# Reordering of the setup phase: transposed-tile evacuation, the adaLN modulation and the first token group's affine and hi/lo split across the Scalar, Vector and Tensor engines

A Trainium2 kernel in raw Bass, reviewed for correctness before it was run.

## The reference

~~~python
import math
import jax, jax.numpy as jnp
from jax import lax
import numpy as np
D_MODEL = 1024
BATCH = 1
SEQ = 1024
DEPTH = 1
HEAD_DIM = 64
MIX_WIDTH = D_MODEL
A_WIDTH = MIX_WIDTH // 2
A_Q_HEADS = A_WIDTH // HEAD_DIM
A_KV_HEADS = A_Q_HEADS // 4
A_GROUP = A_Q_HEADS // A_KV_HEADS
A_KV_WIDTH = A_KV_HEADS * HEAD_DIM
WINDOW = 128
BLOCK = 128
SPAN = BLOCK + 2 * WINDOW
B_WIDTH = MIX_WIDTH - A_WIDTH
B_HEADS = B_WIDTH // (2 * HEAD_DIM)
B_VDIM = 2 * HEAD_DIM
ROPE_THETA = 10000.0
EPS = 1e-6
SCALE = 1.0 / math.sqrt(HEAD_DIM)
NEG = -1e30
IN_SIZES = (A_WIDTH, A_KV_WIDTH, A_KV_WIDTH, A_WIDTH, B_WIDTH, B_WIDTH, B_WIDTH, B_WIDTH)
IN_WIDTH = sum(IN_SIZES)
IN_SPLITS = tuple(int(v) for v in np.cumsum(IN_SIZES)[:-1])
kernel_name = "hymba_swa_sink_diffattn_adaln_encoder"
def _lambda_init(layer_idx):
    return 0.8 - 0.6 * math.exp(-0.3 * layer_idx)
def _rmsnorm(x, gain):
    xf = x.astype(jnp.float32)
    y = xf * lax.rsqrt(jnp.mean(xf * xf, axis=-1, keepdims=True) + EPS)
    return (y * gain.astype(jnp.float32)).astype(x.dtype)
def _rope_tables(positions):
    inv_freq = 1.0 / (ROPE_THETA ** (jnp.arange(0, HEAD_DIM, 2, dtype=jnp.float32) / HEAD_DIM))
    ang = positions.astype(jnp.float32)[..., None] * inv_freq
    ang = jnp.concatenate([ang, ang], axis=-1)
    return jnp.cos(ang), jnp.sin(ang)
def _rope(x, cos, sin):
    shape = cos.shape[:2] + (1,) * (x.ndim - 3) + (HEAD_DIM,)
    cos = cos.reshape(shape)
    sin = sin.reshape(shape)
    xf = x.astype(jnp.float32)
    x1, x2 = jnp.split(xf, 2, axis=-1)
    rot = jnp.concatenate([-x2, x1], axis=-1)
    return (xf * cos + rot * sin).astype(x.dtype)
def _windowed_gqa_sink(q, k, v, sink):
    B, S = q.shape[0], q.shape[1]
    nblk = S // BLOCK
    kp = jnp.pad(k, ((0, 0), (WINDOW, WINDOW), (0, 0), (0, 0)))
    vp = jnp.pad(v, ((0, 0), (WINDOW, WINDOW), (0, 0), (0, 0)))
    qblocks = jnp.moveaxis(q.reshape(B, nblk, BLOCK, A_KV_HEADS, A_GROUP, HEAD_DIM), 1, 0)
    sink_f = sink.astype(jnp.float32)[None, :, :, None, None]
    def one_block(args):
        i, qb = args
        start = i * BLOCK
        kb = lax.dynamic_slice_in_dim(kp, start, SPAN, axis=1)
        vb = lax.dynamic_slice_in_dim(vp, start, SPAN, axis=1)
        s = jnp.einsum('bqkgd,bjkd->bkgqj', qb, kb).astype(jnp.float32) * SCALE
        qpos = start + jnp.arange(BLOCK)
        kpos = start - WINDOW + jnp.arange(SPAN)
        valid = (kpos[None, :] >= 0) & (kpos[None, :] < S) & (jnp.abs(qpos[:, None] - kpos[None, :]) <= WINDOW)
        s = jnp.where(valid, s, NEG)
        m = jnp.maximum(jnp.max(s, axis=-1, keepdims=True), sink_f)
        p = jnp.exp(s - m)
        p = p / (jnp.sum(p, axis=-1, keepdims=True) + jnp.exp(sink_f - m))
        return jnp.einsum('bkgqj,bjkd->bqkgd', p.astype(vb.dtype), vb)
    o = lax.map(one_block, (jnp.arange(nblk), qblocks))
    return jnp.moveaxis(o, 0, 1).reshape(B, S, A_WIDTH)
def _diff_attention(q, k, v, lam, subln_gain, lambda_init):
    B, S = q.shape[0], q.shape[1]
    nblk = S // BLOCK
    qblocks = jnp.moveaxis(q.reshape(B, nblk, BLOCK, B_HEADS, 2, HEAD_DIM), 1, 0)
    def one_block(qb):
        s = jnp.einsum('bqhcd,bjhcd->bhcqj', qb, k).astype(jnp.float32) * SCALE
        p = jax.nn.softmax(s, axis=-1)
        attn = p[:, :, 0] - lam * p[:, :, 1]
        return jnp.einsum('bhqj,bjhe->bqhe', attn.astype(v.dtype), v)
    o = lax.map(one_block, qblocks)
    o = jnp.moveaxis(o, 0, 1).reshape(B, S, B_HEADS, B_VDIM)
    o = _rmsnorm(o, subln_gain) * (1.0 - lambda_init)
    return o.reshape(B, S, B_WIDTH)
def _layer(x, c, cos, sin, w_ada, b_ada, norm_gain, w_in, q_norm_a, k_norm_a, sink_a,
           q_norm_b, k_norm_b, lambda_q1, lambda_k1, lambda_q2, lambda_k2, subln_gain, w_out,
           lambda_init):
    B, S, _ = x.shape
    mod = jax.nn.silu(c) @ w_ada + b_ada
    shift, scale, gate = jnp.split(mod, 3, axis=-1)
    h = _rmsnorm(x, norm_gain) * (1.0 + scale[:, None, :]) + shift[:, None, :]
    proj = h @ w_in
    qa, ka, va, ga, qb, kb, vb, gb = jnp.split(proj, IN_SPLITS, axis=-1)
    qa = _rope(_rmsnorm(qa.reshape(B, S, A_KV_HEADS, A_GROUP, HEAD_DIM), q_norm_a), cos, sin)
    ka = _rope(_rmsnorm(ka.reshape(B, S, A_KV_HEADS, HEAD_DIM), k_norm_a), cos, sin)
    va = va.reshape(B, S, A_KV_HEADS, HEAD_DIM)
    ya = _windowed_gqa_sink(qa, ka, va, sink_a.reshape(A_KV_HEADS, A_GROUP))
    qb = _rope(_rmsnorm(qb.reshape(B, S, B_HEADS, 2, HEAD_DIM), q_norm_b), cos, sin)
    kb = _rope(_rmsnorm(kb.reshape(B, S, B_HEADS, 2, HEAD_DIM), k_norm_b), cos, sin)
    vb = vb.reshape(B, S, B_HEADS, B_VDIM)
    f32 = jnp.float32
    lam = (jnp.exp(jnp.sum(lambda_q1.astype(f32) * lambda_k1.astype(f32)))
           - jnp.exp(jnp.sum(lambda_q2.astype(f32) * lambda_k2.astype(f32))) + lambda_init)
    yb = _diff_attention(qb, kb, vb, lam, subln_gain, lambda_init)
    y = jnp.concatenate([ya * jax.nn.silu(ga), yb * jax.nn.silu(gb)], axis=-1) @ w_out
    return x + gate[:, None, :] * y
def setup_inputs(seed: int = 0) -> dict:
    key = jax.random.key(seed)
    ks = jax.random.split(key, 20)
    f32 = jnp.float32
    nrm = lambda k, shape, s: jax.random.normal(k, shape, f32) * s
    L = DEPTH
    return {
        "x": nrm(ks[0], (BATCH, SEQ, D_MODEL), 1.0),
        "c": nrm(ks[1], (BATCH, D_MODEL), 1.0),
        "positions": (jnp.arange(SEQ, dtype=jnp.int32)[None, :]
                      + jax.random.randint(ks[2], (BATCH, 1), 0, 4096, dtype=jnp.int32)),
        "w_ada": nrm(ks[3], (L, D_MODEL, 3 * D_MODEL), D_MODEL ** -0.5),
        "b_ada": nrm(ks[4], (L, 3 * D_MODEL), 0.02),
        "norm_gain": 1.0 + nrm(ks[5], (L, D_MODEL), 0.05),
        "w_in": nrm(ks[6], (L, D_MODEL, IN_WIDTH), D_MODEL ** -0.5),
        "q_norm_a": 1.0 + nrm(ks[7], (L, HEAD_DIM), 0.05),
        "k_norm_a": 1.0 + nrm(ks[8], (L, HEAD_DIM), 0.05),
        "sink_a": nrm(ks[9], (L, A_Q_HEADS), 0.5),
        "q_norm_b": 1.0 + nrm(ks[10], (L, HEAD_DIM), 0.05),
        "k_norm_b": 1.0 + nrm(ks[11], (L, HEAD_DIM), 0.05),
        "lambda_q1": nrm(ks[12], (L, HEAD_DIM), 0.1),
        "lambda_k1": nrm(ks[13], (L, HEAD_DIM), 0.1),
        "lambda_q2": nrm(ks[14], (L, HEAD_DIM), 0.1),
        "lambda_k2": nrm(ks[15], (L, HEAD_DIM), 0.1),
        "subln_gain": 1.0 + nrm(ks[16], (L, B_VDIM), 0.05),
        "w_out": nrm(ks[17], (L, MIX_WIDTH, D_MODEL), MIX_WIDTH ** -0.5),
    }
def reference(x, c, positions, w_ada, b_ada, norm_gain, w_in, q_norm_a, k_norm_a, sink_a,
              q_norm_b, k_norm_b, lambda_q1, lambda_k1, lambda_q2, lambda_k2, subln_gain, w_out):
    cos, sin = _rope_tables(positions)
    h = x
    for l in range(DEPTH):
        h = _layer(h, c, cos, sin, w_ada[l], b_ada[l], norm_gain[l], w_in[l], q_norm_a[l],
                   k_norm_a[l], sink_a[l], q_norm_b[l], k_norm_b[l], lambda_q1[l], lambda_k1[l],
                   lambda_q2[l], lambda_k2[l], subln_gain[l], w_out[l], _lambda_init(l))
    return h
_drawn_inputs = setup_inputs
def setup_inputs(seed=0):
    import zlib
    import numpy as np
    out = dict(_drawn_inputs(seed))
    spreads = {}
    factors = {'b_ada': 3.169,
     'norm_gain': 3.053,
     'q_norm_a': 8.0,
     'k_norm_a': 8.0,
     'sink_a': 8.0,
     'q_norm_b': 8.0,
     'k_norm_b': 8.0,
     'lambda_q1': 8.0,
     'lambda_k1': 6.333,
     'lambda_q2': 64.0,
     'lambda_k2': 8.0,
     'subln_gain': 3.91}
    for name, (base, spread) in spreads.items():
        noise = np.random.default_rng([zlib.crc32(name.encode()), seed]).standard_normal(out[name].shape)
        drawn = base * np.exp(spread * noise) if base else spread * noise
        out[name] = __import__('jax').numpy.asarray(drawn.astype(out[name].dtype))
    for name, factor in factors.items():
        out[name] = (out[name] * factor).astype(out[name].dtype)
    return out
~~~

## The kernel before

This version passed the check below.

Parts that the change does not touch are left out, as marked.

~~~python
import numpy as np
from contextlib import ExitStack
import concourse.bass as bass
from concourse import mybir
F32 = mybir.dt.float32
F32R = mybir.dt.float32r
I32 = mybir.dt.int32
ACT = mybir.ActivationFunctionType
ALU = mybir.AluOpType
AXX = mybir.AxisListType.X
P = 128
S = 1024
D = 1024
HD = 64
NT = S // P
NK = D // P
CW = 512
HB = 4
HA = 8
GA = 2
NFULL = 6
NPROJ = (NFULL + 1) * NT
EPS = 1e-6
LAMBDA_INIT = 0.2
ROPE_THETA = 10000.0
MAGIC = 1.5 * 2.0 ** 23
PI_IN = 3.1415925
MASKED = -2.0 ** 100
# ... lines 29 to 34 left out
PARAMS, N_PARAMS = columns((("gain", 4 * HD), ("gain_swapped", 4 * HD), ("sink", HA), ("subln", 2 * HD),
                            ("lambdas", 4 * HD), ("c", NK), ("b_shift", NK), ("b_scale", NK),
                            ("norm_gain", NK)))
CONSTS, N_CONSTS = columns((("identity", P), ("halves", HD), ("ones", P), ("band", 3 * P), ("inv_freq", HD // 2),
# ... lines 39 to 46 left out
def hymba_kernel(nc, x, w_ada, w_in, w_kv, w_out, params, positions, b_gate, consts, out, debug=None):
    gates_dram = nc.dram_tensor("gates_dram", [S, D], F32, kind="Internal").ap()
    mem = ExitStack()
    def sb(name, shape, dt=F32):
        return mem.enter_context(nc.sbuf_tensor(name, shape, dt))
    def sem(name):
        return mem.enter_context(nc.semaphore(name))
    def phase_tensors(makers):
        with ExitStack() as scope:
            return [scope.enter_context(nc.sbuf_tensor(n, s, d)) for n, s, d in makers]
    with mem:
# ... lines 58 to 65 left out
        def const(name):
            return cst[:, CONSTS[name][0]:CONSTS[name][1]]
        def param(name):
            return par[:, PARAMS[name][0]:PARAMS[name][1]]
        first = [("qk_b", [P, 2, NT, CW], F32), ("v_b", [P, NT, CW], F32)]
# ... lines 71 to 101 left out
        ps = [mem.enter_context(nc.psum_tensor(f"ps{i}", [P, 2, 512], F32)) for i in range(4)]
# ... lines 103 to 121 left out
        x_squared, x_mean, x_root = sem("x_squared"), sem("x_mean"), sem("x_root")
        x_recip, x_normed, x_turned, x_kept = sem("x_recip"), sem("x_normed"), sem("x_turned"), sem("x_kept")
        setup_dve, setup_act, trig_step = sem("setup_dve"), sem("setup_act"), sem("trig_step")
        mod_cols, mod_done = sem("mod_cols"), sem("mod_done")
        h_affine, h_split, h_ready = sem("h_affine"), sem("h_split"), sem("h_ready")
        w_loaded = [sem(f"w_loaded{i}") for i in range(4)]
        w_hi_done, w_ready, w_slot_free = sem("w_hi_done"), sem("w_ready"), sem("w_slot_free")
# ... lines 129 to 161 left out
        stored = [sem(f"stored{i}") for i in range(2)]
        groups = ((0, 1), (1, 4), (4, 8))
        ROPE0 = 2
        BANK0 = 1
# ... lines 166 to 216 left out
        def _(sp):
# ... lines 218 to 222 left out
            for k in range(NK):
# ... lines 224 to 231 left out
                else:
                    sp.wait_ge(x_turned, k - 3)
                    sp.dma_start(x_in[:, k % 4, :], x[k * P:(k + 1) * P, :]).then_inc(x_loaded[k % 4], 16)
            with sp.Fori(0, NFULL - 1) as ci:
# ... lines 236 to 276 left out
        def _(pool):
            def rope(place, n_heads, t, m):
                n = n_heads * HD
                v = place.rearrange("p (h e d) -> p h e d", h=n_heads, e=2)
                c = tab[:, 0, t, :].unsqueeze(1).broadcast_to([P, n_heads, HD])
                s = tab[:, 1, t, :].rearrange("p (e d) -> p e d", e=2)
                r = rot[:, t % 2, 0:n].rearrange("p (h e d) -> p h e d", h=n_heads, e=2)
                pool.tensor_tensor(heads(sq[:, t % 2, 0:n], n_heads), heads(place, n_heads), c, ALU.mult
                                   ).then_inc(rot_step, 1)
                for e in range(2):
# ... lines 287 to 289 left out
                wait_apart("pool", pool, rot_step, 3 * m + 3)
                pool.tensor_tensor(place, sq[:, t % 2, 0:n], rot[:, t % 2, 0:n], ALU.add).then_inc(rope_done, 1)
            def tables(g, m0):
                wait_apart("pool", pool, rope_done, ROPE0 + m0)
                gain = heads(param("gain"), 4)[:, bass.ds(g, 1), :].rearrange("p o (e d) -> p o e d", e=2)
                swap = heads(param("gain_swapped"), 4)[:, bass.ds(g, 1), :].rearrange("p o (e d) -> p o e d", e=2)
                for i, w in enumerate((gain, swap)):
                    for e in range(2):
                        dst = tab[:, i, :, :].rearrange("p t (e d) -> p t e d", e=2)[:, :, e, :]
                        pool.tensor_tensor(dst, cos_sin[:, i, :, :],
                                           w[:, :, e, :].broadcast_to([P, NT, HD // 2]),
                                           ALU.mult).then_inc(table_done, 1)
            def norm_chunk(ci, g, place, n_heads):
                tables(g, g * NT)
                wait_apart("pool", pool, table_done, 4 * g + 4)
                for t in range(NT):
                    wait_apart("pool", pool, bank_free[t % 4], 2 * ci + t // 4 + 1 + BANK0)
                    rope(place(t), n_heads, t, g * NT + t)
            for b in range(4):
                pool.sem_inc(bank_free[b], BANK0)
# ... lines 310 to 354 left out
            def combine(h, s):
# ... lines 356 to 359 left out
                wait_apart("pool", pool, b_scaled, 4 * h + s // 2 + 1)
                pool.tensor_tensor(prob[:, 0, 0, :], prob[:, 0, 0, :], prob[:, 0, 1, :], ALU.add
                                   ).then_inc(b_attn[0], 1)
            def between(h, more):
# ... lines 364 to 439 left out
            def gain(t):
                wait_apart("pool", pool, c_norm, t + 1)
                yb = y_b[:, bass.ds(t, 1), :].rearrange("p o (h d) -> p (o h) d", h=HB)
                pool.tensor_tensor(yb, yb, param("subln").unsqueeze(1).broadcast_to([P, HB, 2 * HD]), ALU.mult
                                   ).then_inc(c_gain, 1)
            def gated(t, pair, parity):
                wait_apart("pool", pool, gates_in[parity], 16 * pair + 16)
                if exists(t - 2):
                    wait_apart("pool", pool, c_turn, t - 1)
                pool.tensor_tensor(y_cat[:, parity, 0:CW], q_a[:, bass.ds(t, 1), :].rearrange("p o c -> p (o c)"),
                                   gates[:, parity, 0:CW], ALU.mult).then_inc(c_cat, 1)
                wait_apart("pool", pool, c_gain, t + 1)
                pool.tensor_tensor(y_cat[:, parity, CW:D], y_b[:, bass.ds(t, 1), :].rearrange("p o c -> p (o c)"),
                                   gates[:, parity, CW:D], ALU.mult).then_inc(c_cat, 1)
            def token(pair, parity):
                t = 2 * pair + parity
                if exists(t + 2):
                    gain(t + 2)
                    gated(t + 2, pair + 1, parity)
                wait_apart("pool", pool, c_scaled, t + 1)
                wait_apart("pool", pool, x_in_again[parity], 16 * pair + 16)
                pool.tensor_tensor(o_out[:, parity, :], o_out[:, parity, :], x_res[:, parity, :], ALU.add
                                   ).then_inc(c_out, 1)
            for t in range(2):
                gain(t)
            pool.wait_ge(a_pv, 2 * NT)
            for t in range(2):
                gated(t, 0, t)
            token_steps(pool, token)
        @block.scalar
        def _(act):
            act.wait_ge(load, 48)
            act.activation(silu_c, param("c"), ACT.Silu).then_inc(setup_act, 1)
            def split_w(k):
                act.wait_ge(w_loaded[k % 4], 16 * (k // 4 + 1))
                act.activation(w_hi[:, k, :], w_raw[:, k % 4, :], ACT.Copy).then_inc(w_hi_done, 1)
            def square(k):
                act.wait_ge(x_loaded[k % 4], 16 * (k // 4 + 1))
                act.activation(x_sq[:, :], x_in[:, k % 4, :], ACT.Square, accum_out=x_ssq[:, k:k + 1]
                               ).then_inc(x_squared, 1)
            square(0)
            for k in range(NK):
                if k < 4:
                    split_w(k)
                act.wait_ge(x_mean, k + 1)
                act.activation(x_std[:, k:k + 1], x_ms[:, k:k + 1], ACT.Sqrt).then_inc(x_root, 1)
                if k + 1 < NK:
                    square(k + 1)
                act.wait_ge(x_turned, k + 1)
                for half in range(2):
                    act.activation(x_t[half][:, :, k * P:(k + 1) * P], ps[2 + k % 2][:, half, :].rearrange(
                        "p (k s) -> p k s", k=4), ACT.Copy).then_inc(x_kept, 1)
            for k in range(4, NK):
                split_w(k)
            act.wait_ge(mod_done, 2)
            act.wait_ge(x_kept, 2 * NK)
            for a, b in groups:
                for k in range(NK):
                    place = x_t[k // 4][:, k % 4, a * P:b * P]
                    act.activation(place, place, ACT.Identity, bias=shift_b[:, k:k + 1],
                                   scale=scale_a[:, k:k + 1]).then_inc(h_affine, 1)
            act.wait_ge(setup_dve, 4)
            act.activation(cos_sin[:, 0, :, :].rearrange("p t d -> p (t d)"), ang_c, ACT.Sin).then_inc(setup_act, 1)
            act.activation(cos_sin[:, 1, :, :].rearrange("p t d -> p (t d)"), ang_r, ACT.Sin).then_inc(setup_act, 1)
            act.wait_ge(setup_act, 3)
            def refill(ci, n):
                for k in range(NK):
                    if k < NK - 1:
                        act.wait_ge(w_slot_free, (NK - 1) * ci + k + 1)
                    else:
                        act.wait_ge(proj_done, NT * ci + NT)
                    act.wait_ge(w_loaded[k % 4], 32 * ci + 16 * (k // 4) + 48)
                    act.activation(w_hi[:, k, 0:n], w_raw[:, k % 4, 0:n], ACT.Copy).then_inc(w_hi_done, 1)
            def norm_tile(ci, t, m, n):
                act.wait_ge(proj_done, NT * ci + t + 1)
                act.wait_ge(rope_done, m + t + 1)
                act.activation(sq[:, t % 2, 0:n], acc[t % 4][:, 0:n], ACT.Square).then_inc(squared, 1)
                act.wait_ge(ssq_done, 2 * (m + t) + 2)
                act.activation(stat[:, 2, t, 0:n // HD], stat[:, 1, t, 0:n // HD], ACT.Sqrt).then_inc(std_done, 1)
            def copy_tile(ci, t):
                act.wait_ge(proj_done, NT * ci + t + 1)
                act.activation(v_b[:, t, :], acc[t % 4], ACT.Copy).then_inc(bank_free[t % 4], 1)
            def gate_tile(ci, t):
                act.wait_ge(proj_done, NT * ci + t + 1)
                act.wait_ge(gate_stored[t % 2], (ci - 3) * (16 * NT // 2) + 16 * (t // 2) + 16)
                act.activation(sq[:, t % 2, :], acc[t % 4], ACT.Silu).then_inc(bank_free[t % 4], 1)
                act.wait_ge(bank_free[t % 4], 2 * ci + t // 4 + 1 + BANK0)
                act.dma_start(gates_dram[t * P:(t + 1) * P, bass.ds((ci - 3) * CW, CW)], sq[:, t % 2, :]
                              ).then_inc(gate_stored[t % 2], 16)
            with act.Fori(0, 2) as ci:
                for t in range(NT - 1):
                    norm_tile(ci, t, ci * NT, CW)
                refill(ci, CW)
                norm_tile(ci, NT - 1, ci * NT, CW)
            act.wait_ge(gate_sum, NK)
            for t in range(NT - 1):
                copy_tile(2, t)
# ... lines 537 to 554 left out
            act.wait_ge(proj_done, NPROJ)
            for place, src in ((0, 0), (2, 0)):
                act.activation(q_st[:, :, :, place, :], head_q(0), ACT.Copy).then_inc(b_first_hi, 1)
                if place == 0:
                    act.activation(k_st[:, :, :, 0, :], head_k(0), ACT.Copy).then_inc(b_first_hi, 1)
            def set_copy(h, n):
                act.wait_ge(b_set, 6 * h + n + 1)
                act.activation((q1t, q2t, kt)[n % 3][:, n // 3, :],
                               ps[n % 2][:, :, :].rearrange("p a c -> p (a c)"), ACT.Copy).then_inc(b_set_act, 1)
            for n in (0, 2, 4):
                set_copy(0, n)
            def o_copy(h, s, new):
                if s % 2 == 1 and s >= 5 and (new or s < NT + 5):
                    m = (s - 5) // 2
                    act.wait_ge(b_pv, 4 * h + m + 1)
                    act.activation(o_tb[:, m % 2, :], ps[3][:, 0, (m % 2) * 2 * P:(m % 2 + 1) * 2 * P], ACT.Copy
                                   ).then_inc(b_ot, 1)
            def step(h, s, new):
                g = NT * h + s
                if s >= 2 and (new or s < NT + 2):
                    act.wait_ge(b_turn, g - 1)
                    act.activation(at_hi[:, :, (s - 2) // 2 % 2, (s % 2) * P:(s % 2 + 1) * P],
                                   ps[2][:, :, :].rearrange("p a (k s) -> p (a k) s", k=4), ACT.Copy
                                   ).then_inc(b_hi, 1)
                if not new:
                    o_copy(h, s, new)
                    return
                for c in range(2):
                    act.wait_ge(b_max, 2 * g + c + 1)
                    act.activation(prob[:, s % 2, c, :], ps[c][:, :, :].rearrange("p a c -> p (a c)"), ACT.Exp,
                                   bias=bst[:, c, s % NT:s % NT + 1],
                                   accum_out=bst[:, 2 + c, s % NT:s % NT + 1]).then_inc(b_exp, 1)
                if s == NT - 1 and not (isinstance(h, int) and h == HB - 1):
# ... lines 588 to 590 left out
            def keys_a():
                act.wait_ge(a_kset, 1)
                act.activation(kta[:, 0, :], ps[0][:, :, :].rearrange("p a c -> p (a c)"), ACT.Copy
                               ).then_inc(a_kt_act, 1)
            steps(act, step, keys_a)
            def q_copy(i, parity, half):
                act.wait_ge(a_qset, 4 * i + 2 * half + 1)
                act.activation(qa1[:, parity, 4 * half:4 * half + 4, :].rearrange("p h s -> p (h s)"),
                               ps[3][:, 1, :], ACT.Copy).then_inc(a_qt_act, 1)
            def step_a(i, parity, s):
                n = 4 * i + s
                bi, bs = pair_before(i, s)
                if exists(bi):
                    nk = n_keys(bi)
                    act.wait_ge(a_turn, n)
                    act.activation(pt_hi[:, bs // 2, 0:nk, (bs % 2) * 2 * P:(bs % 2 + 1) * 2 * P].rearrange(
                        "p k (h s) -> p h k s", h=2), ps[2][:, :, 0:nk * P].rearrange("p h (k s) -> p h k s", k=nk),
                        ACT.Copy).then_inc(a_hi, 1)
                if exists(i):
                    nk = n_keys(i)
                    act.wait_ge(a_neg, n + 1)
                    for hh in range(2):
                        act.activation(prob_a[:, 2 * (s % 2) + hh, 0:nk * P], ps[s % 2][:, hh, 0:nk * P], ACT.Exp,
                                       bias=ast[:, parity, 1, 2 * s + hh:2 * s + hh + 1],
                                       accum_out=ast[:, parity, 2, 2 * s + hh:2 * s + hh + 1]).then_inc(a_exp, 1)
                if s % 2 == 0 and exists(i - 1):
                    act.wait_ge(a_pv, 2 * i - 1 + s // 2)
                    act.activation(o_ta[:, 1 - parity, s // 2, :], ps[3][:, 0, :], ACT.Copy).then_inc(a_ot, 1)
                if s in (1, 2) and exists(i) and exists(i + 1):
                    q_copy(i + 1, 1 - parity, s - 1)
# ... lines 621 to 631 left out
            def y_hi(t, parity):
                act.wait_ge(c_turn, t + 1)
                act.activation(yt_hi[:, parity, :, :].rearrange("p k s -> p (k s)"),
                               ps[2][:, :, :].rearrange("p a c -> p (a c)"), ACT.Copy).then_inc(c_hi, 1)
            def token(pair, parity):
                t = 2 * pair + parity
# ... lines 638 to 643 left out
        def _(dve):
            dve.memset(ones, 1.0).then_inc(setup_dve, 1)
            dve.memset(gate_row[:, :], 0.0).then_inc(gate_zero, 1)
            dve.wait_ge(load, 48)
            dve.tensor_tensor(param("gain"), param("gain"), const("gain_scale"), ALU.mult).then_inc(setup_dve, 1)
            dve.tensor_tensor(param("gain_swapped"), param("gain_swapped"), const("swap_scale"), ALU.mult
                              ).then_inc(setup_dve, 1)
            n_trig = [0]
            def link(instruction):
                n_trig[0] += 1
                instruction.then_inc(trig_step, 1)
                dve.wait_ge(trig_step, n_trig[0])
            link(dve.tensor_copy(ident_r[:, :], const("identity")))
            link(dve.tensor_copy(pos_f, pos_i))
            link(dve.tensor_tensor(ang.rearrange("p (t d) -> p t d", t=NT),
                                   pos_f.unsqueeze(2).broadcast_to([P, NT, HD // 2]),
                                   const("inv_freq").unsqueeze(1).broadcast_to([P, NT, HD // 2]), ALU.mult))
            def whole_turns(turn):
                link(dve.tensor_scalar(ang_n, ang, 1.0 / (2 * np.pi), turn, ALU.mult, ALU.add))
                link(dve.tensor_scalar(ang_n, ang_n, MAGIC, MAGIC, ALU.add, ALU.subtract))
            def less_turns(place, which):
                for n in which:
                    link(dve.scalar_tensor_tensor(place, ang_n, -two_pi_parts()[n], ang if n == 0 else place,
                                                  ALU.mult, ALU.add))
            def bounded(place, turn):
                link(dve.tensor_scalar(place, place, turn * 2 * np.pi, PI_IN, ALU.add, ALU.min))
                link(dve.tensor_scalar(place, place, -PI_IN, None, ALU.max))
            def angles(k):
                place, turn = (ang_r, 0.0) if k < 4 else (ang_c, 0.25)
                if k % 4 == 0:
                    whole_turns(turn)
                elif k % 4 < 3:
                    less_turns(place, (2 * (k % 4) - 2, 2 * (k % 4) - 1))
                else:
                    bounded(place, turn)
                if k == NK - 1:
                    dve.tensor_copy(small[:, 80:81], ones).then_inc(setup_dve, 1)
            def low_w(k):
                dve.wait_ge(w_hi_done, k + 1)
                dve.tensor_tensor(w_lo[:, k, :], w_raw[:, k % 4, :], w_hi[:, k, :].bitcast(F32), ALU.subtract
                                  ).then_inc(w_ready, 1)
            acc2 = mod_acc[:, :]
            def sum_ada(k):
                dve.wait_ge(ada_in[k % 4], 16 * (k // 4 + 1))
                if k == 0:
                    dve.wait_ge(setup_act, 1)
                    dve.tensor_scalar(acc2, ada[:, 0, :], silu_c[:, 0:1], None, ALU.mult).then_inc(ada_sum, 1)
                else:
                    dve.wait_ge(ada_sum, k)
                    dve.scalar_tensor_tensor(acc2, ada[:, k % 4, :], silu_c[:, k:k + 1], acc2, ALU.mult, ALU.add
                                             ).then_inc(ada_sum, 1)
            for k in range(NK):
                if 2 * k < NK:
                    sum_ada(2 * k)
                dve.wait_ge(x_squared, k + 1)
                dve.tensor_scalar(x_ms[:, k:k + 1], x_ssq[:, k:k + 1], 1.0 / D, EPS, ALU.mult, ALU.add
                                  ).then_inc(x_mean, 1)
                if k < 4:
                    low_w(k)
                angles(k)
                dve.wait_ge(x_root, k + 1)
                dve.reciprocal(x_rstd[:, k:k + 1], x_std[:, k:k + 1]).then_inc(x_recip, 1)
                dve.wait_ge(x_recip, k + 1)
                dve.tensor_scalar(x_in[:, k % 4, :], x_in[:, k % 4, :], x_rstd[:, k:k + 1], None, ALU.mult
                                  ).then_inc(x_normed, 1)
                if 2 * k < NK:
                    sum_ada(2 * k + 1)
            for k in range(4, NK):
                low_w(k)
            dve.wait_ge(mod_cols, 1)
            dve.tensor_tensor(shift_b, ps[0][:, 0, 0:8], param("b_shift"), ALU.add).then_inc(mod_done, 1)
            link(dve.tensor_tensor(scale_a, ps[0][:, 0, 8:16], param("b_scale"), ALU.add))
            dve.scalar_tensor_tensor(scale_a, scale_a, 1.0, param("norm_gain"), ALU.add, ALU.mult
                                     ).then_inc(mod_done, 1)
            for n, (a, b) in enumerate(groups):
                for half in range(2):
                    dve.wait_ge(h_affine, NK * n + 4 * half + 4)
                    dve.tensor_copy(h_hi[:, 4 * half:4 * half + 4, a * P:b * P], x_t[half][:, :, a * P:b * P]
                                    ).then_inc(h_split, 1)
                for half in range(2):
                    dve.wait_ge(h_split, 2 * n + half + 1)
                    low = dve.tensor_tensor(h_lo[:, 4 * half:4 * half + 4, a * P:b * P],
                                            x_t[half][:, :, a * P:b * P],
                                            h_hi[:, 4 * half:4 * half + 4, a * P:b * P].bitcast(F32), ALU.subtract)
                low.then_inc(h_ready, 1)
            def refill(ci, n):
                for k in range(NK):
                    dve.wait_ge(w_hi_done, NK * ci + k + NK + 1)
                    dve.tensor_tensor(w_lo[:, k, 0:n], w_raw[:, k % 4, 0:n], w_hi[:, k, 0:n].bitcast(F32),
                                      ALU.subtract).then_inc(w_ready, 1)
            def norm_tile(ci, t, m, place, n):
                nh = n // HD
                dve.wait_ge(squared, m + t + 1)
                dve.tensor_reduce(stat[:, 0, t, 0:nh], heads(sq[:, t % 2, 0:n], nh), AXX, ALU.add
                                  ).then_inc(ssq_done, 1)
                dve.wait_ge(ssq_done, 2 * (m + t) + 1)
                dve.tensor_scalar(stat[:, 1, t, 0:nh], stat[:, 0, t, 0:nh], 1.0 / HD, EPS, ALU.mult, ALU.add
                                  ).then_inc(ssq_done, 1)
                dve.wait_ge(std_done, m + t + 1)
                dve.reciprocal(stat[:, 3, t, 0:nh], stat[:, 2, t, 0:nh]).then_inc(rstd_done, 1)
                dve.wait_ge(rstd_done, m + t + 1)
                if n < CW:
                    dve.tensor_copy(kv_a[:, t, 2 * HD:4 * HD], acc[t % 4][:, 2 * HD:4 * HD])
                dve.tensor_tensor(heads(place, nh), heads(acc[t % 4][:, 0:n], nh),
                                  stat[:, 3, t, 0:nh].unsqueeze(2).broadcast_to([P, nh, HD]), ALU.mult
                                  ).then_inc(bank_free[t % 4], 1)
            def norm_chunk(ci, m, place, n, next_n):
                for t in range(NT - 1):
                    norm_tile(ci, t, m, place(t), n)
                if next_n:
                    refill(ci, next_n)
                norm_tile(ci, NT - 1, m, place(NT - 1), n)
            with dve.Fori(0, 2) as ci:
                norm_chunk(ci, ci * NT, lambda t: qk_b[:, bass.ds(ci, 1), t, :].rearrange("p o c -> p (o c)"),
                           CW, CW)
            for k in range(NK):
                dve.wait_ge(gate_loaded[k % 4], 16 * (k // 4 + 1))
                dve.wait_ge(gate_sum, k) if k else dve.wait_ge(gate_bias, 16)
                dve.scalar_tensor_tensor(gate_row[:, :], gate_in[:, k % 4, :], silu_c[:, k:k + 1],
                                         gate_row[:, :], ALU.mult, ALU.add).then_inc(gate_sum, 1)
            lam = param("lambdas").rearrange("p (a b d) -> p a b d", a=2, b=2)
            link(dve.tensor_tensor(lam[:, :, 0, :], lam[:, :, 0, :], lam[:, :, 1, :], ALU.mult))
            dve.tensor_reduce(lam_sum, lam[:, :, 0, :], AXX, ALU.add).then_inc(setup_dve, 1)
            dve.tensor_scalar(param("subln"), param("subln"), 1.0 - LAMBDA_INIT, None, ALU.mult
                              ).then_inc(setup_dve, 1)
            refill(2, CW)
# ... lines 770 to 775 left out
            dve.wait_ge(setup_act, 4)
            link(dve.tensor_scalar(neg_sink, param("sink"), -1.0, None, ALU.mult))
            link(dve.tensor_scalar(neg_lam, lam_exp[:, 1:2], lam_exp[:, 0:1], -LAMBDA_INIT, ALU.subtract, ALU.add))
            for n, (st, src) in enumerate(((q_st, head_q(0)), (k_st, head_k(0)))):
                dve.wait_ge(b_first_hi, n + 1)
# ... lines 781 to 797 left out
            def step(h, s, new):
# ... lines 799 to 805 left out
                if s >= 2 and (new or s < NT + 2):
                    dve.wait_ge(b_hi, g - 1)
                    place = slice((s % 2) * P, (s % 2 + 1) * P)
                    dve.tensor_tensor(at_lo[:, :, (s - 2) // 2 % 2, place],
                                      ps[2][:, :, :].rearrange("p a (k s) -> p (a k) s", k=4),
                                      at_hi[:, :, (s - 2) // 2 % 2, place].bitcast(F32), ALU.subtract
                                      ).then_inc(b_lo, 1)
                write_y(h, s)
# ... lines 814 to 823 left out
                if s % 2 == 1:
                    dve.wait_ge(b_small, 2 * g + 2)
                    dve.scalar_tensor_tensor(prob[:, 1, 0, :], prob[:, 1, 1, :], bst[:, 6, j:j + 1],
                                             prob[:, 1, 0, :], ALU.mult, ALU.add).then_inc(b_attn[1], 1)
            def keys_a():
                dve.wait_ge(a_kset, 2)
# ... lines 830 to 835 left out
            def step_a(i, parity, s):
# ... lines 837 to 847 left out
                if s == 3 and exists(i):
                    dve.wait_ge(a_neg, n + 1)
                    dve.tensor_tensor(ast[:, parity, 3, :], ast[:, parity, 1, :], param("sink"), ALU.add
                                      ).then_inc(a_sink, 1)
                if s == 1 and exists(i - 2):
# ... lines 853 to 858 left out
                if exists(bi):
                    nk = n_keys(bi)
                    place = pt_hi[:, bs // 2, 0:nk, (bs % 2) * 2 * P:(bs % 2 + 1) * 2 * P]
                    low = pt_lo[:, bs // 2, 0:nk, (bs % 2) * 2 * P:(bs % 2 + 1) * 2 * P]
                    dve.wait_ge(a_hi, n)
                    dve.tensor_tensor(low.rearrange("p k (h s) -> p h k s", h=2),
                                      ps[2][:, :, 0:nk * P].rearrange("p h (k s) -> p h k s", k=nk),
                                      place.rearrange("p k (h s) -> p h k s", h=2).bitcast(F32), ALU.subtract
                                      ).then_inc(a_lo, 1)
                if s == 0 and exists(i - 1):
                    dve.wait_ge(a_sink_exp, i)
                    dve.tensor_tensor(ast[:, 1 - parity, 5, :], ast[:, 1 - parity, 4, :], ast[:, 1 - parity, 2, :],
                                      ALU.add).then_inc(a_den, 1)
                    dve.wait_ge(a_den, 2 * i - 1)
                    dve.reciprocal(ast[:, 1 - parity, 6, :], ast[:, 1 - parity, 5, :]).then_inc(a_den, 1)
# ... lines 874 to 884 left out
            def sums(t, parity):
                dve.wait_ge(c_sq, t + 1)
                dve.tensor_reduce(y_stat[:, 0, bass.ds(t, 1), :].rearrange("p o h -> p (o h)"),
                                  y_sq[:, parity, :, :], AXX, ALU.add).then_inc(c_ssq, 1)
            def means(t0, t1, n):
                dve.wait_ge(c_ssq, t1)
                dve.tensor_scalar(y_stat[:, 1, t0:t1, :], y_stat[:, 0, t0:t1, :], 1.0 / (2 * HD), EPS,
                                  ALU.mult, ALU.add).then_inc(c_mean, 1)
            def reciprocals(t0, t1, n):
                dve.wait_ge(c_std, n)
# ... lines 895 to 904 left out
            for t in range(NT - 2, NT):
                sums(t, t % 2)
            means(NT - 2, NT, 2)
            def y_low(t, parity):
                dve.wait_ge(c_hi, t + 1)
                dve.tensor_tensor(yt_lo[:, parity, :, :].rearrange("p k s -> p (k s)"),
                                  ps[2][:, :, :].rearrange("p a c -> p (a c)"),
                                  yt_hi[:, parity, :, :].rearrange("p k s -> p (k s)").bitcast(F32), ALU.subtract
                                  ).then_inc(c_lo, 1)
            def token(pair, parity):
                t = 2 * pair + parity
                if exists(t + 2):
                    normed(t + 2)
                if exists(t + 1):
                    y_low(t + 1, 1 - parity)
                dve.wait_ge(c_mm, t + 1)
                if exists(t - 2):
                    dve.wait_ge(stored[parity], 16 * pair)
                dve.tensor_tensor(o_out[:, parity, :], ps[parity][:, :, :].rearrange("p a c -> p (a c)"),
                                  gate_row[:, :], ALU.mult).then_inc(c_scaled, 1)
            reciprocals(NT - 2, NT, 2)
            y_low(0, 0)
            token_steps(dve, token)
        @block.tensor
        def _(pe):
            ident = const("identity")
            pe.wait_ge(load, 48)
            pe.wait_ge(setup_dve, 3)
            def turn_x(t):
                pe.wait_ge(x_normed, t + 1)
                if t >= 2:
                    pe.wait_ge(x_kept, 2 * (t - 1))
                for k in range(NK):
                    last = pe.transpose(ps[2 + t % 2][:, k // 4, (k % 4) * P:(k % 4 + 1) * P],
                                        x_in[:, t % 4, k * P:(k + 1) * P], ident)
                last.then_inc(x_turned, 1)
            for t in range(5):
                turn_x(t)
            pe.wait_ge(ada_sum, NK)
            for j in range(16):
                last = pe.matmul(ps[0][:, 0, j:j + 1], mod_acc[:, j * P:(j + 1) * P], ones, start=True, stop=True)
            last.then_inc(mod_cols, 1)
            for t in range(5, NT):
                turn_x(t)
            pe.wait_ge(mod_done, 2)
            def proj_chunk(ci, n):
                for t in range(NT):
                    pe.wait_ge(bank_free[t % 4], 2 * ci + t // 4 + BANK0)
                    if t in (0, 1, 4):
                        pe.wait_ge(h_ready, (0, 1, 4).index(t) + 1)
                    tok = slice(t * P, (t + 1) * P)
                    for k in range(NK):
                        if t == 0:
                            pe.wait_ge(w_ready, NK * ci + k + 1)
                        pe.matmul(acc[t % 4][:, 0:n], h_hi[:, k, tok], w_hi[:, k, 0:n], start=(k == 0), stop=False)
                        pe.matmul(acc[t % 4][:, 0:n], h_hi[:, k, tok], w_lo[:, k, 0:n], start=False, stop=False)
                        last = pe.matmul(acc[t % 4][:, 0:n], h_lo[:, k, tok], w_hi[:, k, 0:n], start=False,
                                         stop=(k == NK - 1))
                        if t == NT - 1 and k < NK - 1:
                            last.then_inc(w_slot_free, 1)
                    last.then_inc(proj_done, 1)
            with pe.Fori(0, NFULL) as ci:
                proj_chunk(ci, CW)
            pe.wait_ge(gate_sum, NK)
            for half in range(2):
                last = pe.matmul(ps[2][:, half, :], const("ones"), gate_row[:, half * 512:(half + 1) * 512],
                                 start=True, stop=True)
            last.then_inc(gate_mm, 1)
            proj_chunk(NFULL, 4 * HD)
            def sets(h, which):
                if which[0] > 0:
                    pass
                elif isinstance(h, int):
                    pe.wait_ge(b_first_hi, 3)
                    pe.wait_ge(b_first_lo, 2)
                else:
                    pe.wait_ge(b_stage, 10 * h)
                for n in which:
                    if n >= 2 and n % 2 == 0:
# ... lines 984 to 1185 left out
def constants():
# ... lines 1187 to 1197 left out
    put("inv_freq", np.float32(1.0) / np.float32(ROPE_THETA) ** (np.arange(0, HD, 2, dtype=np.float32) / np.float32(HD)))
    scale = np.repeat(np.float32([HD ** -0.5, 1.0, HD ** -0.5, 1.0]), HD)
    put("gain_scale", scale)
    sign = np.tile(np.repeat(np.float32([-1.0, 1.0]), HD // 2), 4)
    put("swap_scale", scale * sign)
    return c
def kernel(x, c, positions, w_ada, b_ada, norm_gain, w_in, q_norm_a, k_norm_a, sink_a, q_norm_b, k_norm_b,
# ... lines 1205 to 1216 left out
    params = np.concatenate([
        rows(np.concatenate(gains)), rows(np.concatenate(swapped)), rows(a(sink_a)[0]), rows(a(subln_gain)[0]),
        rows(np.concatenate([a(v)[0] for v in (lambda_q1, lambda_k1, lambda_q2, lambda_k2)])),
        cols(a(c)[0]), cols(b[0:D]), cols(b[D:2 * D]), cols(a(norm_gain)[0])], axis=1)
    w = a(w_in)[0]
    starts = (1280, 1792, 2304, 768, 2816, 0)
# ... lines 1223 to 1229 left out
    args = [nc.dram_tensor(f"in_{n}", v.shape, mybir.dt.from_np(v.dtype), kind="ExternalInput").ap()
            for n, v in arrays.items()]
    out = nc.dram_tensor("out", (S, D), F32, kind="ExternalOutput").ap()
# ... lines 1233 to 1236 left out
~~~

## The change

The change lets the first projection start earlier. ScalarE evacuates each transposed x tile one trip later, so it no longer waits for the transpose in the same trip. The modulation columns are computed on TensorE after four transposes and finished on VectorE in trip 5, and the first token group is scaled and shifted while the last x tiles are still in flight. VectorE then splits that group into high and low parts before the second half of the weight remainders, so that TensorE's first projection tile becomes ready sooner.

~~~diff
--- before.py
+++ after.py
@@ -476,29 +476,39 @@
             def square(k):
                 act.wait_ge(x_loaded[k % 4], 16 * (k // 4 + 1))
                 act.activation(x_sq[:, :], x_in[:, k % 4, :], ACT.Square, accum_out=x_ssq[:, k:k + 1]
                                ).then_inc(x_squared, 1)
+            def keep(k):
+                act.wait_ge(x_turned, k + 1)
+                for half in range(2):
+                    act.activation(x_t[half][:, :, k * P:(k + 1) * P], ps[2 + k % 2][:, half, :].rearrange(
+                        "p (k s) -> p k s", k=4), ACT.Copy).then_inc(x_kept, 1)
+            def affine(n):
+                a, b = groups[n]
+                for k in range(NK):
+                    place = x_t[k // 4][:, k % 4, a * P:b * P]
+                    act.activation(place, place, ACT.Identity, bias=shift_b[:, k:k + 1],
+                                   scale=scale_a[:, k:k + 1]).then_inc(h_affine, 1)
             square(0)
             for k in range(NK):
                 if k < 4:
                     split_w(k)
                 act.wait_ge(x_mean, k + 1)
                 act.activation(x_std[:, k:k + 1], x_ms[:, k:k + 1], ACT.Sqrt).then_inc(x_root, 1)
                 if k + 1 < NK:
                     square(k + 1)
-                act.wait_ge(x_turned, k + 1)
-                for half in range(2):
-                    act.activation(x_t[half][:, :, k * P:(k + 1) * P], ps[2 + k % 2][:, half, :].rearrange(
-                        "p (k s) -> p k s", k=4), ACT.Copy).then_inc(x_kept, 1)
+                if k >= 1:
+                    keep(k - 1)
+                if k == 5:
+                    act.wait_ge(mod_done, 2)
+                    act.wait_ge(x_kept, 2 * k)
+                    affine(0)
+            keep(NK - 1)
             for k in range(4, NK):
                 split_w(k)
-            act.wait_ge(mod_done, 2)
             act.wait_ge(x_kept, 2 * NK)
-            for a, b in groups:
-                for k in range(NK):
-                    place = x_t[k // 4][:, k % 4, a * P:b * P]
-                    act.activation(place, place, ACT.Identity, bias=shift_b[:, k:k + 1],
-                                   scale=scale_a[:, k:k + 1]).then_inc(h_affine, 1)
+            affine(1)
+            affine(2)
             act.wait_ge(setup_dve, 4)
             act.activation(cos_sin[:, 0, :, :].rearrange("p t d -> p (t d)"), ang_c, ACT.Sin).then_inc(setup_act, 1)
             act.activation(cos_sin[:, 1, :, :].rearrange("p t d -> p (t d)"), ang_r, ACT.Sin).then_inc(setup_act, 1)
             act.wait_ge(setup_act, 3)
@@ -707,15 +717,15 @@
                 dve.tensor_scalar(x_in[:, k % 4, :], x_in[:, k % 4, :], x_rstd[:, k:k + 1], None, ALU.mult
                                   ).then_inc(x_normed, 1)
                 if 2 * k < NK:
                     sum_ada(2 * k + 1)
-            for k in range(4, NK):
-                low_w(k)
-            dve.wait_ge(mod_cols, 1)
-            dve.tensor_tensor(shift_b, ps[0][:, 0, 0:8], param("b_shift"), ALU.add).then_inc(mod_done, 1)
-            link(dve.tensor_tensor(scale_a, ps[0][:, 0, 8:16], param("b_scale"), ALU.add))
-            dve.scalar_tensor_tensor(scale_a, scale_a, 1.0, param("norm_gain"), ALU.add, ALU.mult
-                                     ).then_inc(mod_done, 1)
+                if k == 5:
+                    dve.wait_ge(mod_cols, 1)
+                    dve.tensor_tensor(shift_b, ps[0][:, 0, 0:8], param("b_shift"), ALU.add).then_inc(mod_done, 1)
+                    link(dve.tensor_tensor(scale_a, ps[0][:, 0, 8:16], param("b_scale"), ALU.add))
+                    dve.scalar_tensor_tensor(scale_a, scale_a, 1.0, param("norm_gain"), ALU.add, ALU.mult
+                                             ).then_inc(mod_done, 1)
+            dve.wait_ge(x_turned, NK)
             for n, (a, b) in enumerate(groups):
                 for half in range(2):
                     dve.wait_ge(h_affine, NK * n + 4 * half + 4)
                     dve.tensor_copy(h_hi[:, 4 * half:4 * half + 4, a * P:b * P], x_t[half][:, :, a * P:b * P]
@@ -725,8 +735,11 @@
                     low = dve.tensor_tensor(h_lo[:, 4 * half:4 * half + 4, a * P:b * P],
                                             x_t[half][:, :, a * P:b * P],
                                             h_hi[:, 4 * half:4 * half + 4, a * P:b * P].bitcast(F32), ALU.subtract)
                 low.then_inc(h_ready, 1)
+                if n == 0:
+                    for k in range(4, NK):
+                        low_w(k)
             def refill(ci, n):
                 for k in range(NK):
                     dve.wait_ge(w_hi_done, NK * ci + k + NK + 1)
                     dve.tensor_tensor(w_lo[:, k, 0:n], w_raw[:, k % 4, 0:n], w_hi[:, k, 0:n].bitcast(F32),
@@ -937,15 +950,15 @@
                 for k in range(NK):
                     last = pe.transpose(ps[2 + t % 2][:, k // 4, (k % 4) * P:(k % 4 + 1) * P],
                                         x_in[:, t % 4, k * P:(k + 1) * P], ident)
                 last.then_inc(x_turned, 1)
-            for t in range(5):
+            for t in range(4):
                 turn_x(t)
             pe.wait_ge(ada_sum, NK)
             for j in range(16):
                 last = pe.matmul(ps[0][:, 0, j:j + 1], mod_acc[:, j * P:(j + 1) * P], ones, start=True, stop=True)
             last.then_inc(mod_cols, 1)
-            for t in range(5, NT):
+            for t in range(4, NT):
                 turn_x(t)
             pe.wait_ge(mod_done, 2)
             def proj_chunk(ci, n):
                 for t in range(NT):
~~~

## The check

The check is the build for the chip, then a run in the instruction-level simulator with its race detector on. The run must end, and the outputs must be finite and agree with the reference within bounds. The ways it can end:

A. it passes
B. a data race: two accesses to the same memory (SBUF, PSUM or DRAM) that nothing orders, a PSUM bank conflict among them
C. a semaphore race: a wait that different increments can meet, or an increment or clear that is not ordered with a wait and can change what the wait sees
D. deadlock or hang: instructions wait on each other for ever, whether the build finds the cycle, the simulator stops, or the run times out
E. NaN or inf turns up in an output or on the way
F. wrong values: finite, but they differ from the reference by more than the check allows
G. a read of memory that was never written or still holds another tile's data, or an access out of bounds
H. the build refuses the kernel: no space, an operand or instruction that the hardware rules do not allow, or a check of the builder such as low-precision accumulation
I. the chip stops the program with an error

## The review, before the run

**Cycles between engines (highest risk).** The new ScalarE order at trip k is `x_mean`, Sqrt, `square(k + 1)`, `keep(k - 1)`.
- `turn_x(t)` waits for `x_kept >= 2 * (t - 1)`, which means `keep(t - 2)`. That now runs in ScalarE trip t-1, and nothing before it needs `turn_x(t)`.
- `square(k + 1)` needs the x load that waits for `x_turned >= k - 2`. That needs only `keep(k - 5)`, long done.
- In trip 5, ScalarE issues the root, `square(6)` and `keep(4)` (`x_turned >= 5`), then waits for `mod_done >= 2`.
- VectorE reaches its trip-5 block after `x_root >= 6`, which ScalarE has already signalled, and then waits for `mod_cols`.
- TensorE gives `mod_cols` after `turn_x(3)` and `ada_sum >= 8`. VectorE reaches that count at the end of its trip 3.
- `turn_x(4)` comes after the modulation matmuls and needs `x_normed >= 5` and `x_kept >= 6`. Both come earlier than anything that waits on it.
- VectorE trip 6 needs `x_squared >= 7`, issued before ScalarE's `mod_done` wait. There is no cycle.

**Counts.**
- `keep` runs for 0..6 in the loop and 7 after it, giving 16 increments. At k = 5 the wait `2 * k` is 10, and keeps 0..4 have supplied exactly 10.
- `affine(0..2)` gives 24 increments in the old order, matching `NK * n + 4 * half + 4`.
- `mod_done` still ends at 2.
- `link` counts in program order, so its use between `angles(5)` and `angles(6)` is consistent.

**x_t.** Group 0 is columns 0:128, which only `keep(0)` writes. Keeps 5..7 write columns from 640 on, so the early in-place affine is not overwritten. VectorE reading 0:128 while ScalarE writes other columns is the kind of overlap the old version already had.

**PSUM.**
- Transposes alternate `ps[2]` and `ps[3]`, guarded by `x_kept`.
- The modulation uses `ps[0]`, and TensorE's `mod_done >= 2` wait protects it before projection.
- `mod_done` and `h_ready >= 1` no longer imply `x_kept` is 16, so projection can begin while `keep(6)` or `keep(7)` reads `ps[2]` or `ps[3]`.
- This is safe if `acc` lies in `ps[0]` and `ps[1]`. The gate matmul supports that reading: it writes both halves of `ps[2]` with no `bank_free` wait between projection chunks. Four 512-wide accumulators fit the other two tensors exactly.

**SBUF reuse.** Tensors of successive phases share memory, and `h_hi`/`h_lo` may lie over the setup buffers. Formerly `low_w(7)` ordered this through `w_hi_done`; now explicit waits do.
- `x_in`: TensorE's reads end at `x_turned` 8, covered by the new `dve.wait_ge(x_turned, NK)`. ScalarE's reads are covered by `x_squared >= 8`.
- `x_sq`: covered by `x_squared >= 8`.
- `mod_acc`: TensorE's reads are covered by `mod_cols`.
- `ada`: read only by VectorE, with all sums complete before `mod_cols`.

**Weights.** `split_w(4..7)` needs reloads of slots freed by `low_w(0..3)`, which stay in the first four trips. `low_w(4..7)` after group 0 waits for `w_hi_done` 5..8. ScalarE reaches those splits without waiting for h work. TensorE's first tile waits for `w_ready` per k. `affine(1)` follows the splits and waits on nothing VectorE does later.

**Numerics and initialisation.** Arithmetic and operands are unchanged. `shift_b` and `scale_a` are written before `mod_done` reaches 2, and `affine(0)` waits for that. The Trainium skill's ScalarE activation page says cheap functions such as identity and copy are in every table set, so the interleaving with Sqrt does not threaten values.

**Least trusted place.** `mod_done` used to imply that all x tiles were evacuated and all weight remainders were done; now it implies only trip 5. A left-out wait in the sync or Pool stream using it as a proxy would break, as would `small` columns shared between the modulation and the row statistics. The visible waiters, ScalarE and TensorE, are both sound, and the added `x_turned` wait shows the memory reuse was considered.

Chances: A 0.89, B 0.05, C 0.01, D 0.02, E 0.005, F 0.015, G 0.005, H 0.003, I 0.002.

Forecast: A.

## The result

The version passed the check.

## An earlier try

An earlier version of this change failed with a data race:

~~~text
RaceCondition: Single-core race (core 0)
WRITE(h_hi) without proper synchronization with prior op READ(x_in) which is PE instruction #65, but this WRITE is only synchronized with PE instructions through #64.
Prior Instruction I-3615 :  PE Matmult wait:S[x_kept]>=10 out=[dt.float32@ps2_set:[[1024, 128], [1, 128]]] in=[dt.float32@cst_set:[[1248, 128], [1, 128]], dt.float32@x_in_set+2048:[[4096, 128], [1, 128]]] start_tensor_calc=True stop_tensor_calc=True is_transpose=True tile_size=(128, 128) tile_position=(0, 0) 
Current Instruction I-2331 : DVE TensorCopy wait:S[h_affine]>=8 out=[dt.float32r@h_hi_set+4096:[[8192, 128], [1024, 4], [1, 128]]] in=[dt.float32@q_a_set:[[4096, 128], [1024, 4], [1, 128]]]  update:S[h_split]++1
~~~

From that version to this one:

~~~diff
--- before.py
+++ after.py
@@ -718,18 +718,19 @@
                                   ).then_inc(x_normed, 1)
                 if 2 * k < NK:
                     sum_ada(2 * k + 1)
                 if k == 5:
                     dve.wait_ge(mod_cols, 1)
                     dve.tensor_tensor(shift_b, ps[0][:, 0, 0:8], param("b_shift"), ALU.add).then_inc(mod_done, 1)
                     link(dve.tensor_tensor(scale_a, ps[0][:, 0, 8:16], param("b_scale"), ALU.add))
                     dve.scalar_tensor_tensor(scale_a, scale_a, 1.0, param("norm_gain"), ALU.add, ALU.mult
                                              ).then_inc(mod_done, 1)
+            dve.wait_ge(x_turned, NK)
             for n, (a, b) in enumerate(groups):
                 for half in range(2):
                     dve.wait_ge(h_affine, NK * n + 4 * half + 4)
                     dve.tensor_copy(h_hi[:, 4 * half:4 * half + 4, a * P:b * P], x_t[half][:, :, a * P:b * P]
                                     ).then_inc(h_split, 1)
                 for half in range(2):
                     dve.wait_ge(h_split, 2 * n + half + 1)
                     low = dve.tensor_tensor(h_lo[:, 4 * half:4 * half + 4, a * P:b * P],
                                             x_t[half][:, :, a * P:b * P],
~~~

## Which parts matter

Each of these was run through the same check:

- the change without its part at lines 488 to 500 (from `act.wait_ge(x_turned, k + 1)`) of the kernel before: passed the check
- the change without its part at lines 711 to 717 (from `for k in range(4, NK):`) of the kernel before: deadlocked ("DeadlockException: Deadlock detected! / simulate(): machine quiescent with 17 timeline(s) still parked — deadlock: /   core 0 I-1209: parked on SemWait { wait: SyncWait { sync_type: semaphore, id: 121, ant_name: Some("mod_done"), wait_mode: sem_ge_imm, wait_value: Some(2), wait_reg: None }, receive_overhead_ns: 4 }")

## Why

**VectorE must not overwrite setup memory that TensorE still reads.** The earlier try decides this one. Its race was `WRITE(h_hi)` against `READ(x_in)`, with the write ordered only through TensorE instruction #64.

The count explains that number. `turn_x(0)` to `turn_x(3)` make 32 transposes, the modulation matmuls make 16, and `turn_x(4)` and `turn_x(5)` make 16 more, so 64 in all. Instruction #65 opens `turn_x(6)`. The printed wait `S[x_kept]>=10` agrees, since `2 * (t - 1)` is 10 at t = 6.

VectorE reached #64 through `x_root`. Its trip 7 waits for `x_root >= 8`. ScalarE issues that root after `keep(5)`, which waits for `x_turned >= 6`. `keep(6)` comes after the root, so nothing covered the last two tiles. `h_affine >= 8` adds nothing, because `affine(0)` follows only `keep(4)`.

In the kernel before, two edges covered this. The affine came after `act.wait_ge(x_kept, 2 * NK)`, and `low_w(4..7)` ran before the split and waited for `w_hi_done`. The change takes both away for group 0.

The one line added since is `dve.wait_ge(x_turned, NK)`. The last transpose of `turn_x(7)` gives the eighth increment, and matmuls complete in program order, so all of TensorE's `x_in` reads are covered. ScalarE's `x_in` reads are covered by `x_squared >= 8`.

**The early wait for `mod_done`.** In trip 5 ScalarE issues the root, `square(6)` and `keep(4)`, then waits for `mod_done >= 2`. VectorE supplies both increments at the end of its own trip 5, after `x_root >= 6`, which ScalarE has already given. It also waits for `mod_cols`. TensorE gives that after four transposed tiles and `ada_sum >= 8`, which VectorE reaches at the end of trip 3.

The run without the VectorE part shows how narrow this is. There `mod_done` comes after VectorE's loop. VectorE stops in trip 6 at `x_root >= 7`, and ScalarE issues that root only in its own trip 6, behind the `mod_done` wait of trip 5. The report shows a stream parked on `mod_done` at 2. Of the waiters shown, this is ScalarE by code order: TensorE would still be at `turn_x(6)`, waiting for `x_normed >= 7`.

**In-place affine of group 0.** `affine(0)` touches columns 0:128, which only `keep(0)` writes. The wait `2 * k` is 10 at k = 5, exactly what keeps 0 to 4 have given. A wait for `2 * NK` there would hang, because keeps 5 to 7 are later in the same stream (not run).

**The deferred evacuation.** `turn_x(t)` needs `keep(t - 2)`, now in ScalarE trip t - 1, and nothing ahead of it there needs `turn_x(t)`. The run without this ScalarE part also passed, so the new VectorE and TensorE orders pass with the old ScalarE order too.

**Weight remainders.** `low_w(4..7)` now runs behind group 0, in index order, and waits for `w_hi_done` 5 to 8. ScalarE's splits come before `affine(1)` and need nothing from group 0. `w_ready` still counts to 8 in index order.

**PSUM.** TensorE's first projection matmuls may start while `keep(7)` reads `ps[3]`, since `w_ready` 1 to 4 are given early. The definition of `acc` is left out. The gate matmul into `ps[2]` between projection chunks suggests that `acc` uses `ps[0]` and `ps[1]`, and the pass with the race detector on agrees.

The evidence does not settle whether moving `turn_x(4)` behind the modulation matmuls is needed. By reading, the old place makes no cycle; not run. Nothing shown says how much time is gained.

## On a chip

The Trainium skill's PSUM page says that two engines on one bank and quadrant at once raise an error and can lose data, and the new order lets projection matmuls overlap the last evacuations; their separation rests on the left-out definition of `acc` and on the simulator's pass. No chip run or timing is shown.

## The review in hindsight

The forecast was right. The deciding step was the `x_in` item: "TensorE's reads end at `x_turned` 8, covered by the new `dve.wait_ge(x_turned, NK)`". It treated the added wait as a needed edge, and the earlier try raced on exactly that pair when the wait was absent.

The trace of trips 5 and 6 was also right. It noted that `square(6)` and the trip-5 root are issued ahead of ScalarE's `mod_done` wait, and that VectorE's block sits in trip 5. The deadlocked run shows what happens when that block stays after the loop.

One account is incomplete. The review says of the old ordering that "Formerly `low_w(7)` ordered this through `w_hi_done`". The old affine's place after `x_kept >= 16` carried the same order through `h_affine`, and that second edge was lost for group 0 as well. The conclusion is not affected.

## What to carry to other kernels

When work is hoisted ahead of a wait, list everything that wait used to order, including the reuse of memory by other tensors, and check that each lost edge is carried by some other wait, adding one where it is not. Count the last instruction of the reading engine that the remaining waits really cover; in the earlier try they stopped two tiles short. When a wait is moved inside a loop trip, check that its producer is reached without any signal that the waiter gives after that point.
